# Weight-block sums moved to accumulating DMAs in DRAM, and the GLA gate projection moved to hi/lo F32R matmuls

A Trainium2 kernel in Tile, reviewed for correctness before it was run.

## The reference

~~~python
import jax, jax.numpy as jnp
from jax import lax
import numpy as np
D_MODEL = 1024
BATCH = 1
SEQ = 1024
DEPTH = 1
HGRN_WIDTH = D_MODEL
HGRN_HEADS = 8
HGRN_EXPAND = HGRN_WIDTH // HGRN_HEADS
HGRN_HEAD_V = HGRN_WIDTH // HGRN_HEADS
HGRN_FDIM = HGRN_HEADS * HGRN_EXPAND
GLA_HEADS = 4
GLA_KEY = D_MODEL // 2
GLA_VAL = D_MODEL
GLA_HEAD_K = GLA_KEY // GLA_HEADS
GLA_HEAD_V = GLA_VAL // GLA_HEADS
GLA_GATE_RANK = 16
GLA_GATE_TAU = 16.0
N_BRANCH = 2
CHUNK = 64
EPS = 1e-6
F_FLOOR = 1e-20
IN_SPLITS = (HGRN_FDIM, HGRN_FDIM, HGRN_WIDTH, HGRN_WIDTH,
             GLA_KEY, GLA_KEY, GLA_VAL, GLA_VAL,
             GLA_GATE_RANK,
             N_BRANCH * D_MODEL)
D_IN = sum(IN_SPLITS)
IN_OFFSETS = tuple(int(v) for v in np.cumsum(IN_SPLITS)[:-1])
kernel_name = "hybrid_hgrn2_gla_adaln"
def rms_norm(x, w):
    xf = x.astype(jnp.float32)
    y = xf * lax.rsqrt(jnp.mean(xf * xf, axis=-1, keepdims=True) + EPS)
    return (y * w.astype(jnp.float32)).astype(x.dtype)
def chunked_gated_linear_attention(q, k, v, log_a, scale):
    B, T, H, K = q.shape
    V = v.shape[-1]
    n = T // CHUNK
    f32 = jnp.float32
    def to_chunks(t):
        return t.astype(f32).reshape(B, n, CHUNK, H, t.shape[-1]).transpose(1, 0, 3, 2, 4)
    qc, kc, vc, gc = to_chunks(q * scale), to_chunks(k), to_chunks(v), to_chunks(log_a)
    causal = jnp.tril(jnp.ones((CHUNK, CHUNK), dtype=bool))[:, :, None]
    def step(S, inp):
        qi, ki, vi, gi = inp
        b = jnp.cumsum(gi, axis=2)
        o_inter = jnp.einsum('bhck,bhkv->bhcv', qi * jnp.exp(b), S)
        diff = b[:, :, :, None, :] - b[:, :, None, :, :]
        decay = jnp.where(causal, jnp.exp(jnp.minimum(diff, 0.0)), 0.0)
        scores = jnp.einsum('bhtk,bhsk,bhtsk->bhts', qi, ki, decay)
        o_intra = jnp.einsum('bhts,bhsv->bhtv', scores, vi)
        b_last = b[:, :, -1:, :]
        S_new = S * jnp.exp(b_last[:, :, 0, :])[..., None] + jnp.einsum(
            'bhsk,bhsv->bhkv', ki * jnp.exp(b_last - b), vi)
        return S_new, o_inter + o_intra
    S0 = jnp.zeros((B, H, K, V), f32)
    _, o = lax.scan(step, S0, (qc, kc, vc, gc))
    return o.transpose(1, 0, 3, 2, 4).reshape(B, T, H, V).astype(v.dtype)
def hgrn2_branch(hq, hf, hi, hz, lb, norm_w):
    B, T, _ = hq.shape
    q = jax.nn.silu(hq).reshape(B, T, HGRN_HEADS, HGRN_EXPAND)
    fr = hf.astype(jnp.float32).reshape(B, T, HGRN_HEADS, HGRN_EXPAND)
    lb = jnp.clip(lb.astype(jnp.float32), 0.0, 1.0).reshape(HGRN_HEADS, HGRN_EXPAND)
    f = lb + (1.0 - lb) * jax.nn.sigmoid(fr)
    log_f = jnp.log(jnp.maximum(f, F_FLOOR))
    k = (1.0 - lb) * jax.nn.sigmoid(-fr)
    v = hi.reshape(B, T, HGRN_HEADS, HGRN_HEAD_V)
    o = chunked_gated_linear_attention(q, k, v, log_f, 1.0)
    o = rms_norm(o.reshape(B, T, HGRN_WIDTH), norm_w)
    return o * jax.nn.silu(hz)
def gla_branch(gq, gk, gv, gz, ga, alpha_w, alpha_b, norm_w):
    B, T, _ = gq.shape
    q = gq.reshape(B, T, GLA_HEADS, GLA_HEAD_K)
    k = gk.reshape(B, T, GLA_HEADS, GLA_HEAD_K)
    v = gv.reshape(B, T, GLA_HEADS, GLA_HEAD_V)
    log_a = jax.nn.log_sigmoid((ga @ alpha_w + alpha_b).astype(jnp.float32)) / GLA_GATE_TAU
    log_a = log_a.reshape(B, T, GLA_HEADS, GLA_HEAD_K)
    o = chunked_gated_linear_attention(q, k, v, log_a, GLA_HEAD_K ** -0.5)
    o = rms_norm(o, norm_w)
    return o.reshape(B, T, GLA_VAL) * jax.nn.silu(gz)
def setup_inputs(seed: int = 0) -> dict:
    key = jax.random.key(seed)
    ks = jax.random.split(key, 16)
    f32 = jnp.float32
    nrm = lambda k, shape, s: jax.random.normal(k, shape, f32) * s
    return {
        "x": nrm(ks[0], (BATCH, SEQ, D_MODEL), 1.0),
        "c": nrm(ks[1], (BATCH, D_MODEL), 1.0),
        "ada_w": nrm(ks[2], (DEPTH, D_MODEL, 3 * D_MODEL), 0.5 * D_MODEL ** -0.5),
        "ada_b": nrm(ks[3], (DEPTH, 3 * D_MODEL), 0.01),
        "norm_w": 1.0 + nrm(ks[4], (DEPTH, D_MODEL), 0.02),
        "w_in": nrm(ks[5], (DEPTH, D_MODEL, D_IN), D_MODEL ** -0.5),
        "hgrn_lb_logits": nrm(ks[6], (DEPTH, HGRN_FDIM), 0.5),
        "hgrn_norm_w": 1.0 + nrm(ks[7], (DEPTH, HGRN_WIDTH), 0.02),
        "gla_alpha_w": nrm(ks[8], (DEPTH, GLA_GATE_RANK, GLA_KEY), GLA_GATE_RANK ** -0.5),
        "gla_alpha_b": nrm(ks[9], (DEPTH, GLA_KEY), 0.1),
        "gla_norm_w": 1.0 + nrm(ks[10], (DEPTH, GLA_HEAD_V), 0.02),
        "w_branch": nrm(ks[11], (DEPTH, N_BRANCH, HGRN_WIDTH, D_MODEL), HGRN_WIDTH ** -0.5),
        "w_out": nrm(ks[12], (DEPTH, D_MODEL, D_MODEL), D_MODEL ** -0.5),
        "final_norm_w": 1.0 + nrm(ks[13], (D_MODEL,), 0.02),
    }
def reference(x, c, ada_w, ada_b, norm_w, w_in, hgrn_lb_logits, hgrn_norm_w, gla_alpha_w,
              gla_alpha_b, gla_norm_w, w_branch, w_out, final_norm_w):
    B, T, _ = x.shape
    c_act = jax.nn.silu(c)
    p = jax.nn.softmax(hgrn_lb_logits.astype(jnp.float32), axis=0)
    lb_all = jnp.cumsum(p, axis=0) - p[0:1]
    for l in range(DEPTH):
        mod = c_act @ ada_w[l] + ada_b[l]
        shift, scale, gate = jnp.split(mod, 3, axis=-1)
        h = rms_norm(x, norm_w[l]) * (1.0 + scale[:, None, :]) + shift[:, None, :]
        proj = h @ w_in[l]
        hq, hf, hi, hz, gq, gk, gv, gz, ga, mg = jnp.split(proj, IN_OFFSETS, axis=-1)
        y_h = hgrn2_branch(hq, hf, hi, hz, lb_all[l], hgrn_norm_w[l])
        y_g = gla_branch(gq, gk, gv, gz, ga, gla_alpha_w[l], gla_alpha_b[l], gla_norm_w[l])
        u_h = y_h @ w_branch[l, 0]
        u_g = y_g @ w_branch[l, 1]
        mg = jax.nn.sigmoid(mg.reshape(B, T, N_BRANCH, D_MODEL))
        merged = mg[:, :, 0] * u_h + mg[:, :, 1] * u_g
        x = x + gate[:, None, :] * (merged @ w_out[l])
    return rms_norm(x, final_norm_w)
_drawn_inputs = setup_inputs
def setup_inputs(seed=0):
    import zlib
    import numpy as np
    out = dict(_drawn_inputs(seed))
    spreads = {}
    factors = {'ada_b': 8.0,
     'norm_w': 8.0,
     'hgrn_norm_w': 8.0,
     'gla_alpha_b': 8.0,
     'gla_norm_w': 8.0,
     'final_norm_w': 2.741}
    for name, (base, spread) in spreads.items():
        noise = np.random.default_rng([zlib.crc32(name.encode()), seed]).standard_normal(out[name].shape)
        drawn = base * np.exp(spread * noise) if base else spread * noise
        out[name] = __import__('jax').numpy.asarray(drawn.astype(out[name].dtype))
    for name, factor in factors.items():
        out[name] = (out[name] * factor).astype(out[name].dtype)
    return out
~~~

## The kernel before

This version passed the check below.

Parts that the change does not touch are left out, as marked.

~~~python
import heapq
from collections import deque
from contextlib import ExitStack
import concourse.bass as bass
import concourse.tile as tile
from concourse import mybir
from concourse.masks import make_identity
from concourse._compat import with_exitstack
F32 = mybir.dt.float32
F32R = mybir.dt.float32r
I32 = mybir.dt.int32
AF = mybir.ActivationFunctionType
ALU = mybir.AluOpType
P = 128
D = 1024
T = 1024
KT = D // P
NCH = T // P
EPS = 1e-6
F_FLOOR = 1e-20
TAU = 16.0
C_HQ, C_HF, C_HI, C_HZ = 0, 1024, 2048, 3072
C_GQ, C_GK, C_GV, C_GZ, C_GA, C_MG = 4096, 4608, 5120, 6144, 7168, 7184
N_SLOTS = 46
EVICT_FIRST = 300
PACE, PACE_H = 1.08, 1.15
PRODUCTS = (1, 2, 5, 3, 6, 7, 4)
SUMS = {5: 0, 6: 1, 3: 2, 7: 3}
OUT_PRODUCTS = (1, 5, 3, 6, 7, 2, 4)
class Slots:
# ... lines 31 to 37 left out
    def get(self, shape, dtype=F32):
        i = heapq.heappop(self.free_list)[-1]
        self.serial += 1
        t = self.pool.tile([P] + list(shape), dtype, tag=f"s{i}", name=f"b{self.serial}")
        self.owner[id(t)] = (i, t)
        return t
    def free(self, *tiles, sent=False):
        for t in tiles:
            self.freed += 1
            heapq.heappush(self.free_list, (self.now + (self.behind if sent else 0), self.freed, self.owner.pop(id(t))[0]))
class Halves:
    def __init__(self, slots):
        self.slots, self.open, self.owner = slots, deque(), {}
    def get(self):
# ... lines 52 to 58 left out
        return v
    def free(self, *views, sent=False):
        for v in views:
            v, left = self.owner.pop(id(v))
# ... lines 63 to 76 left out
):
# ... lines 78 to 80 left out
    cp = ctx.enter_context(tc.tile_pool(name="const", bufs=1))
    sp = ctx.enter_context(tc.tile_pool(name="slots", bufs=1))
    dp = ctx.enter_context(tc.tile_pool(name="dram", bufs=1, space=bass.MemoryType.DRAM))
    ps_d = ctx.enter_context(tc.tile_pool(name="ps_d", bufs=2, space=bass.MemoryType.PSUM))
    ps_s = ctx.enter_context(tc.tile_pool(name="ps_s", bufs=1, space=bass.MemoryType.PSUM))
    ps_m = ctx.enter_context(tc.tile_pool(name="ps_m", bufs=2, space=bass.MemoryType.PSUM))
    S = Slots(sp, N_SLOTS)
    Q = Halves(S)
    cnt = [0]
    def dtile():
        cnt[0] += 1
        return ps_d.tile([P, T], F32, tag="d", name=f"pd{cnt[0]}")
    def mtile():
        cnt[0] += 1
        return ps_m.tile([P, 512], F32, tag="m", name=f"pm{cnt[0]}")
    sc_ps = ps_s.tile([P, T], F32, name="sc_ps")
    ident = cp.tile([P, P], F32, name="ident")
    make_identity(nc, ident)
    ones = cp.tile([P, P], F32, name="ones")
    nc.gpsimd.memset(ones, 1.0)
    eps_t = cp.tile([P, 1], F32, name="eps_t")
    nc.gpsimd.memset(eps_t, EPS)
    one_t = ones[:, 0:1]
    cs32 = cp.tile([P, KT, 32], F32, name="cs32")
    nc.gpsimd.memset(cs32, 0.0)
    ones_r = cp.tile([P, P], F32R, name="ones_r")
    nc.gpsimd.tensor_copy(ones_r, ones)
    R_C, R_SH, R_SC, R_NW = 0, 8, 16, 24
    R_LB, R_HN, R_AB, R_GN = 32, 40, 48, 52
    rows_c = cp.tile([8, P], F32, name="rows_c")
    rows_a = cp.tile([24, P], F32, name="rows_a")
    rows_b = cp.tile([22, P], F32, name="rows_b")
    vec = cp.tile([P, 54], F32, name="vec")
# ... lines 114 to 136 left out
    cs = cp.tile([P, KT], F32, name="cs")
    nc.scalar.activation(cs, vec[:, R_C:R_C + 8], AF.Sigmoid)
    warm = cp.tile([P, 1], F32, name="warm")
# ... lines 140 to 142 left out
    def acts(name):
        return [[dp.tile([P, T], F32, name=f"{name}{half}{i}") for i in range(4)] for half in range(2)]
    h_d, yg_d, yh_d = acts("h"), acts("yg"), acts("yh")
    scT = cp.tile([P, NCH, P], F32, name="scT")
    blk = cp.tile([P, NCH, 32], F32, name="blk")
    xb = cp.tile([P, 32, 80], F32, name="xb")
    scT_f = scT.rearrange("p c t -> p (c t)")
    xb_f = xb.rearrange("p b c -> p (b c)")
    h_hi = [S.get([T], F32R) for _ in range(KT)]
    h_lo = [S.get([T], F32R) for _ in range(KT)]
    hT = {}
    ssx = cp.tile([P, NCH], F32, name="ssx")
    rsx = cp.tile([P, NCH], F32, name="rsx")
    modv = cp.tile([P, 2, KT], F32, name="modv")
    amul = cp.tile([P, KT], F32, name="amul")
    def split(src, hi=None, lo=None):
        if hi is None:
            hi = S.get(list(src.shape[1:]), F32R)
            lo = S.get(list(src.shape[1:]), F32R)
        nc.scalar.copy(hi, src)
        nc.vector.tensor_sub(lo, src, hi.bitcast(F32))
        return hi, lo
    held = tc.keep_in_program_order
    def pinned_split(src, hi=None, lo=None):
        if hi is None:
            hi, lo = (S.get(list(src.shape[1:]), F32R) for _ in range(2))
        held(nc.scalar.copy(hi, src))
        nc.vector.tensor_sub(lo, src, hi.bitcast(F32))
        return hi, lo
    def square_x(t, xt):
        acc, r = ssx[:, t:t + 1], rsx[:, t:t + 1]
        junk = S.get([D])
        nc.scalar.activation(junk, xt, AF.Square, accum_out=acc)
        S.free(junk)
        nc.scalar.activation(r, acc, AF.Sqrt, bias=eps_t, scale=1.0 / D)
    def scale_x(t, xt):
        r = rsx[:, t:t + 1]
        nc.vector.reciprocal(r, r)
        nc.vector.tensor_scalar_mul(xt, xt, r)
    turned = {}
    def keep_busy(n):
        for _ in range(n):
            nc.tensor.matmul(sc_ps[:, 512:640], ones, ident, start=True, stop=True)
    def turn_x(half, xs, d):
        if d % 2 == 0:
            hT[half, d // 2] = S.get([2, 512])
        turned[half, d] = mtile()
        for i in range(4):
            nc.tensor.transpose(turned[half, d][:, i * P:(i + 1) * P], xs[i][:, d * P:(d + 1) * P], ident)
        if d == KT - 1:
            S.free(*xs)
    def copy_x(half, d):
        nc.scalar.copy(hT[half, d // 2][:, d % 2, :], turned.pop((half, d)))
    def transpose_x(half, xs, d):
        turn_x(half, xs, d)
        copy_x(half, d)
    def make_h(half, d):
        b = hT[half, d // 2][:, d % 2, :]
        sl = slice(half * 512, half * 512 + 512)
        nc.scalar.activation(b, b, AF.Identity, bias=modv[:, 0, d:d + 1], scale=amul[:, d:d + 1])
        split(b, h_hi[d][:, sl], h_lo[d][:, sl])
    def store_h(half):
        for i in range(4):
# ... lines 206 to 254 left out
    NG = 6
# ... lines 256 to 265 left out
    def load_wg(k):
        if k in (3, 4):
            raws[k] = S.get([T])
        else:
            raws[k] = xb_f[:, (k % 5 % 3) * 768:(k % 5 % 3) * 768 + 768]
        nc.sync.dma_start(raws[k][:, 0:NG * P], w_in[0, k * P:(k + 1) * P, C_GQ:C_GQ + NG * P])
    def wg_parts(k):
        return ((raws[k][:, 0:512], wa_hi[k // 2][:, k % 2, :], wa_lo[k // 2][:, k % 2, :]),
                (raws[k][:, 512:768], wb_hi[k // 4][:, k % 4, :], wb_lo[k // 4][:, k % 4, :]))
    def prep_hi(k):
        for raw, hi, _ in wg_parts(k):
            nc.scalar.copy(hi, raw)
    def prep_lo(k):
        for raw, hi, lo in wg_parts(k):
            nc.vector.tensor_sub(lo, raw, hi.bitcast(F32))
        raw = raws.pop(k)
        if k in (3, 4):
            S.free(raw)
    def prep_wg(k):
        prep_hi(k)
        prep_lo(k)
    g_state = {}
    wga = cp.tile([P, KT, 16], F32, name="wga")
    nc.gpsimd.dma_start(wga, w_in[0, :, C_GA:C_GA + 16].rearrange("(k p) f -> p k f", p=P))
    def qk_out(f, half, ps):
        dst = Q.get()
        if f < 4:
            nc.vector.tensor_scalar_mul(dst, ps, P ** -0.5)
        else:
            nc.vector.tensor_copy(dst, ps)
        nc.gpsimd.dma_start(qk_d[f][:, half * 512:half * 512 + 512], dst)
        Q.free(dst, sent=True)
    def make_ga(half):
        pg = mtile()
        nc.vector.memset(pg, 0.0)
        for r in range(2):
            for j in range(4):
                d = r * 4 + j
                nc.tensor.matmul(pg[32 * j:32 * j + 16, :], wga[:, d, :], hT[half, d // 2][:, d % 2, :],
                                 start=(r == 0), stop=(r == 1))
        nc.scalar.copy(ga4[:, half * 512:half * 512 + 512], pg)
        if half == 0:
            S.free(*[hT[half, i] for i in range(4)])
    acc0 = [dtile(), dtile()]
    accs = [acc0[f // 2][:, (f % 2) * 512:(f % 2) * 512 + 512] for f in range(4)]
    accs += [sc_ps[:, 0:512], sc_ps[:, 512:1024]]
    def product(half, d, f, n):
        a, b = ((0, h_hi), (0, h_lo), (1, h_hi))[n]
        nc.tensor.matmul(accs[f], wg(a, d, f), b[d][:, half * 512:half * 512 + 512],
                         start=(d == 0 and n == 0), stop=(d == KT - 1 and n == 2))
    def products(d, ns):
        for n in ns:
            for f in range(NG):
# ... lines 319 to 329 left out
    keep_busy(6)
    hT[0, 0] = S.get([2, 512])
    turned[0, 0] = mtile()
    for i in range(4):
# ... lines 334 to 337 left out
        scale_x(i, x_t[i])
        nc.tensor.transpose(turned[0, 0][:, i * P:(i + 1) * P], x_t[i][:, 0:P], ident)
        keep_busy((4, 4, 3, 0)[i])
        if i == 2:
# ... lines 342 to 346 left out
    for bi, (d0, nd) in enumerate(blocks):
# ... lines 348 to 380 left out
        else:
            late = x_t2 if bi == 3 else ()
            for i, xt in enumerate(late[:2]):
                square_x(4 + i, xt)
                scale_x(4 + i, xt)
            products(d0, (0, 1))
            if bi > 1:
                transpose_x(0, x_t, nxt[0])
            for i, xt in enumerate(late[2:]):
                square_x(6 + i, xt)
            mm_mod(bi + 1)
# ... lines 392 to 396 left out
            if bi == 1:
                prep_hi(3)
            for i, xt in enumerate(late[2:]):
                scale_x(6 + i, xt)
            products(d0 + 1, (1, 2))
        if bi == 0:
            load_wg(5)
        elif bi == 1:
            load_mod(4)
            x_t2.extend(load_x(t) for t in range(4, 6))
    products(KT - 1, (0,))
    for d in range(2):
        transpose_x(1, x_t2, d)
    for f in range(NG):
        for n in (1, 2):
            product(0, KT - 1, f, n)
    make_h(1, 0)
    ga4, aw4 = S.get([T]), S.get([512])
    nc.gpsimd.memset(aw4, 0.0)
    for j in range(4):
        nc.gpsimd.dma_start(aw4[32 * j:32 * j + 16, :], alpha_w[0])
    store_h(0)
    make_ga(0)
    qk_d = [dp.tile([P, T], F32, name=f"qk{f}") for f in range(NG)]
    for f in range(NG):
        qk_out(f, 0, accs[f])
        if f == 2:
            make_h(1, 1)
    order.close()
    def first_group():
        for d in range(KT):
            if d + 2 < KT:
                transpose_x(1, x_t2, d + 2)
                make_h(1, d + 2)
            if d == KT - 3:
                store_h(1)
            for f in range(NG):
                for n in range(3):
                    product(1, d, f, n)
                if d == KT - 1:
                    qk_out(f, 1, accs[f])
                if f % 2:
                    yield
        S.free(*wa_hi, *wa_lo, *wb_hi, *wb_lo)
    lb = cp.tile([P, 8], F32, name="lb")
    oml = cp.tile([P, 8], F32, name="oml")
    lmx = cp.tile([P, 8], F32, name="lmx")
    lsm = cp.tile([P, 8], F32, name="lsm")
    def lower_bound():
# ... lines 446 to 454 left out
        nc.vector.tensor_scalar(lb, lb, 0.0, 1.0, ALU.max, ALU.min)
        nc.vector.tensor_scalar(oml, lb, -1.0, 1.0, ALU.mult, ALU.add)
    eye32 = cp.tile([P, 32], F32, name="eye32")
    nc.gpsimd.tensor_add(eye32, ident[:, 0:32], ident[:, 32:64])
    nc.gpsimd.tensor_add(eye32, eye32, ident[:, 64:96])
    nc.gpsimd.tensor_add(eye32, eye32, ident[:, 96:128])
# ... lines 461 to 465 left out
    SRC = (0, 1, 0, 2, 0, 1)
    masks = {}
    for n in (1, 4):
        m = cp.tile([P, 8 // n, 6, n], F32, name=f"mask{n}")
# ... lines 470 to 475 left out
    m = cp.tile([P, 1, 16], F32, name="mask16")
# ... lines 477 to 482 left out
    tots = [cp.tile([P, 376], F32, name=f"tot{i}") for i in range(2)]
# ... lines 484 to 508 left out
    class Feat:
        raws, parts, more = 1, 2, 0
        def calls(self, u):
            return u >= 3 and u % 2
        def __init__(self, src, rhs, done, w=P):
            self.src, self.rhs, self.done, self.w = src, rhs, done, w
        def load(self):
# ... lines 516 to 525 left out
    def attention(q, k, f, v, V, post, early, lead=3):
# ... lines 527 to 531 left out
        TT = nc.vector.tensor_tensor
        M = ALU.mult
        def bc(ap, shape):
            return ap.to_broadcast([P] + shape)
        q4, f4, k4 = (z.rearrange("p (b g r) -> p b g r", g=8, r=4) for z in (q, f, k))
        X = xb[:, :, 32:80].rearrange("p b (g s) -> p b g s", s=6)
# ... lines 538 to 566 left out
        X = xf.rearrange("p (g s n) -> p g s n", s=6, n=4)
# ... lines 568 to 702 left out
    class Stream:
# ... lines 704 to 725 left out
        def go(self, loads=2, preps=1):
            n = len(self.jobs)
            for i, job in enumerate(self.jobs):
                self.ahead(i, loads + 2 * job.more, 0)
                for u, _ in enumerate(job.run()):
                    if job.calls(u):
                        self.ahead(i, loads + 2 * job.more, preps + (job.more if u else 0))
# ... lines 733 to 735 left out
        def weave(self, units):
            self.units += units
            S.now = self.units
            for track in (self.side, self.back):
                if not track:
                    continue
                entry = track[0]
                if self.units < entry[3]:
                    continue
                entry[1] -= units * entry[2]
                while entry[1] <= 0:
                    try:
                        entry[1] += next(entry[0])
                    except StopIteration:
                        track.popleft()
                        break
    stream = Stream()
    J = stream.jobs
    alphas = {}
    def put_act(acts, d, y):
        for half in range(2):
            nc.gpsimd.dma_start(acts[half][d // 2][:, d % 2 * 512:d % 2 * 512 + 512], y[:, half * 512:half * 512 + 512])
        S.free(y, sent=True)
    def alpha_half(half):
        if half == 0:
            lower_bound()
            alphas.update((h, S.get([T])) for h in range(2))
        z, m = S.get([2, 512]), S.get([2, 512])
        sl = slice(half * 512, half * 512 + 512)
        for h in range(2):
            pz = mtile()
            nc.tensor.matmul(pz, aw4[:, h * P:(h + 1) * P], ga4[:, sl], start=True, stop=True)
            nc.scalar.activation(z[:, h, :], pz, AF.Identity, bias=vec[:, R_AB + h:R_AB + h + 1])
        yield
        nc.vector.tensor_scalar_min(m, z, 0.0)
        nc.vector.scalar_tensor_tensor(z, m, 2.0, z, ALU.mult, ALU.subtract)
        yield
        nc.scalar.activation(z, z, AF.Exp)
        nc.scalar.activation(z, z, AF.Ln, bias=one_t)
        yield
        nc.vector.tensor_sub(m, m, z)
        yield
        for h in range(2):
            nc.scalar.activation(alphas[h][:, sl], m[:, h, :], AF.Exp, scale=1.0 / TAU)
        S.free(z, m)
    def alpha_side(pair):
        zs = {}
        while len(S.free_list) < 6:
            yield 1
        for h in pair:
            zb = zs[h] = S.get([T])
            for th in range(2):
                pz = mtile()
                nc.tensor.matmul(pz, aw4[:, h * P:(h + 1) * P], ga4[:, th * 512:(th + 1) * 512],
                                 start=True, stop=True)
                nc.scalar.activation(zb[:, th * 512:(th + 1) * 512], pz, AF.Identity,
                                     bias=vec[:, R_AB + h:R_AB + h + 1])
            yield 2
        S.free(ga4, aw4)
        for h in pair:
            m = alphas[h] = S.get([T])
            nc.vector.tensor_scalar_min(m, zs[h], 0.0)
            nc.vector.scalar_tensor_tensor(zs[h], m, 2.0, zs[h], ALU.mult, ALU.subtract)
            yield 2
        for h in pair:
# ... lines 801 to 806 left out
        for h in pair:
            nc.scalar.activation(alphas[h], alphas[h], AF.Exp, scale=1.0 / TAU)
            S.free(zs[h])
        yield 3
# ... lines 811 to 817 left out
    def inverse_root(dst, sq, n):
        hi, lo = split(sq)
        yield 2
        for half in range(2):
            sl = slice(half * 512, half * 512 + 512)
            pn = mtile()
            nc.tensor.matmul(pn, ones_r, hi[:, sl], start=True, stop=False)
# ... lines 825 to 862 left out
    k3_d = dp.tile([P, T], F32, name="k3")
# ... lines 864 to 880 left out
    def start_side(gen, wait=1, pace=PACE):
        stream.side.append([gen, 0, pace, stream.units + wait])
    gla_k, gla_z = {}, {}
    for h in range(4):
# ... lines 885 to 932 left out
    def hgrn_attention(h):
# ... lines 934 to 955 left out
        if h == 7:
            yield 2
            rst = S.get([T])
            yield from inverse_root(rst, ssq[0], D)
            S.free(ssq[0])
            rst_h[0] = rst
    hgrn = []
    for h in range(8):
        hgrn.append(Feat(col(C_HQ + h * P), rhs_h, hq_done(h)))
        def f_done(ps, h=h):
            hf_done(h)(ps)
            start_side(hgrn_attention(h), 5, PACE_H)
        hgrn.append(Feat(col(C_HF + h * P), rhs_h, f_done))
        hgrn.append(Feat(col(C_HZ + h * P), rhs_h, silu_done(h_state, ("z", h))))
    sso = cp.tile([P, NCH, 2], F32, name="sso")
    rso = cp.tile([P, NCH], F32, name="rso")
    xr = [None] * NCH
    fnw = [None]
    def part_of(acts, kh, half, kk):
        return acts[half][kh * 2 + kk]
    def new_factors(acts, name):
        f = {}
        for p, kh, half in ((1, 0, 0), (2, 1, 0), (3, 1, 1)):
            f[p] = [part_of(acts, kh, half, kk) for kk in range(2)]
        for p in (1, 2, 3, 5, 6, 7, 4):
            if p not in f:
                f[p] = [dp.tile([P, T], F32, name=f"{name}{p}{kk}") for kk in range(2)]
        return f
    f_x = new_factors(h_d, "fx")
    def branch(n, d):
        return w_branch[0, n, :, d * P:(d + 2) * P]
    sources = [[col(C_MG + n * D + d * P, 2 * P) for d in range(0, 8, 2)] for n in (1, 0)]
    sources += [[branch(n, d) for d in range(0, 8, 2)] for n in (1, 0)]
    w_sums = [[[dp.tile([P, T], F32, name=f"ws{b}{j}{i}") for i in range(4)] for j in range(2)] for b in range(4)]
    summed_up = set()
    paused = [False]
    def load_blocks(b, i):
        src = sources[b][i]
        x = [S.get([4, 2, P]) for _ in range(2)]
        for kh in range(2):
            nc.sync.dma_start(x[kh].rearrange("p k a f -> p k (a f)"),
                              src[kh * 512:(kh + 1) * 512, :].rearrange("(k p) f -> p k f", p=P))
        return x
    def weight_sums(b, i, x1, x2):
        s1, s2 = S.get([2, 4, P]), S.get([2, 4, P])
        parts = {5: s1[:, 0], 6: s1[:, 1], 3: s2[:, 0], 7: s2[:, 1]}
        add = nc.vector.tensor_add
        held(add(parts[7], x1[:, :, 0], x1[:, :, 1]))
        yield 1
        held(add(parts[5], x1[:, :, 1], x2[:, :, 1]))
        yield 1
        held(add(parts[6], parts[7], x2[:, :, 1]))
        yield 1
        held(add(parts[3], parts[6], x2[:, :, 0]))
        for p, q in SUMS.items():
            nc.gpsimd.dma_start(w_sums[b][i // 2][q][:, i % 2 * 512:i % 2 * 512 + 512],
                                parts[p].rearrange("p k f -> p (k f)"))
        S.free(x1, x2)
        S.free(s1, s2, sent=True)
        summed_up.add((b, i))
    def prepare():
        todo = [(b, i) for b in range(4) for i in range(4)]
        blocks_of = {}
        for n in range(len(todo) + 1):
            while n < len(todo) and (len(S.free_list) < 11 or paused[0]):
                yield 1
            if n < len(todo):
                blocks_of[n] = load_blocks(*todo[n])
            if n:
                yield from weight_sums(*todo[n - 1], *blocks_of.pop(n - 1))
            yield 7
    H = {}
    raw_f, raw_w, wt = {}, {}, {}
    GROUPS = [(b, p) for b in range(4) for p in PRODUCTS]
    BUILT = [g for g in GROUPS if g[0] != 1]
    X_OF = {1: (0, 0), 2: (1, 0), 4: (1, 1)}
    BANK = {1: "a", 2: "a", 5: "e", 3: "e", 6: "b", 7: "b", 4: "b"}
    quads = {}
    acts_of = {2: yg_d, 3: yh_d}
    QUAD = {1: "11", 2: "21", 3: "22", 5: "11", 6: "22", 7: "12", 4: "21"}
    outs = [None] * 4
    def fetch_factor(g):
        b, p = g
        raw_f[g] = [S.get([T]) for _ in range(2)]
        for kk in range(2):
            nc.sync.dma_start(raw_f[g][kk], f_x[p][kk])
    def load_quad(b, z):
        quads[b, z] = [S.get([T]) for _ in range(2)]
        for kk in range(2):
            nc.sync.dma_start(quads[b, z][kk], part_of(acts_of[b], int(z[0]) - 1, int(z[1]) - 1, kk))
    def scale_quad(b, z):
        half = int(z[1]) - 1
        rst = rst_h[0][:, half * 512:half * 512 + 512].unsqueeze(1).to_broadcast([P, 2, 512])
        for t in quads[b, z]:
# ... lines 1050 to 1056 left out
    def build(g):
        b, p = g
        H[g] = []
        for part in range(2):
            H[g].append([S.get([2, 512], F32R) for _ in range(2)])
        srcs = raw_f.pop(g) if b < 2 else quads[b, QUAD[p]]
        for kk, src in enumerate(srcs):
            hi, lo = (z[kk].rearrange("p a t -> p (a t)") for z in H[g])
            if p == 3:
                nc.scalar.activation(hi, src, AF.Copy, scale=-1.0)
                nc.vector.scalar_tensor_tensor(lo, src, -1.0, hi.bitcast(F32), ALU.mult, ALU.subtract)
            else:
                nc.scalar.copy(hi, src)
                nc.vector.tensor_sub(lo, src, hi.bitcast(F32))
            if b < 2:
                S.free(src)
        if b >= 2 and p in (7, 4):
            drop_quad(b, QUAD[p])
    def load_duo(b, p, j):
        t = raw_w[b, p, j] = S.get([2, 512])
        if p in SUMS:
            assert {(b, 2 * j), (b, 2 * j + 1)} <= summed_up
            nc.sync.dma_start(t.rearrange("p a f -> p (a f)"), w_sums[b][j][SUMS[p]])
        else:
            kh, f = X_OF[p]
            for a in range(2):
                nc.sync.dma_start(t[:, a, :].rearrange("p (k f) -> p k f", k=4),
                                  sources[b][2 * j + a][kh * 512:(kh + 1) * 512, f * P:(f + 1) * P].rearrange(
                                      "(k p) f -> p k f", p=P))
    def prep_duo(*duo):
        t = raw_w.pop(duo)
        hi, lo = S.get([2, 512], F32R), S.get([2, 512], F32R)
        nc.scalar.copy(hi, t)
        nc.vector.tensor_sub(lo, t, hi.bitcast(F32))
        S.free(t)
        wt[duo] = (hi, lo)
    class Banks:
        def __init__(self):
            self.free_list = deque()
        def lend(self, views):
            self.free_list.extendleft(views)
        def get(self):
            return self.free_list.popleft()
        def free(self, v):
            self.free_list.append(v)
    R = Banks()
    class Pair:
        def __init__(self, b, i):
            self.b, self.i = b, i
            self.bank, self.snap = {}, {}
        def snap_of(self, key, scale=1.0):
            t = Q.get()
            if scale == 1.0:
                nc.scalar.copy(t, self.bank[key])
            else:
                nc.scalar.activation(t, self.bank[key], AF.Copy, scale=scale)
            return t
        def seed(self):
# ... lines 1115 to 1161 left out
    DUOS = [(b, p, j) for b, p in GROUPS for j in range(2)]
# ... lines 1163 to 1192 left out
    gate1_d = [dp.tile([P, T], F32, name=f"gate1_{d}") for d in range(8)]
# ... lines 1194 to 1229 left out
    w4_d = {p: [dp.tile([P, T], F32, name=f"wo{p}{kk}") for kk in range(2)] for p in OUT_PRODUCTS}
    w_rows = w_out[0].rearrange("(i two p) c -> two p i c", two=2, p=P)
    wy, w4_raw, W4 = {}, {}, {}
    def load_wy(kk):
        for kh in range(2):
            for f in range(2):
                t = wy[kh, f] = S.get([2, 512])
                nc.sync.dma_start(t, w_rows[kh][:, 2 * kk:2 * kk + 2, f * 512:f * 512 + 512])
    def keep_wy(p, kk, kh, f):
        nc.gpsimd.dma_start(w4_d[p][kk], wy[kh, f].rearrange("p a f -> p (a f)"))
    def gate_wy(kk, n):
# ... lines 1241 to 1440 left out
    def begin():
        fetch_factor(GROUPS[0])
        ahead(0, 2, 0)
    def begin_2():
        build(GROUPS[0])
        fetch_factor(GROUPS[1])
        ahead(0, 4, 1)
    V_COLS = (C_GV, C_HI)
    v_d = [dp.tile([T, D], F32, name=f"v{s}") for s in range(2)]
    vs_d = {p: [dp.tile([P, T], F32, name=f"vs{p}{kk}") for kk in range(2)] for p in SUMS}
    summed_v = set()
    W_AT = {1: (0, 0), 2: (1, 0), 5: (0, 1), 3: (1, 0), 6: (0, 1), 7: (0, 0), 4: (1, 1)}
    RAW_X = {1: (0, 0), 2: (1, 0), 3: (1, 1)}
    wq, xq = {}, {}
    def w_block(s, kh, f, kk):
        r = kh * 512 + kk * 256
        return w_in2[r:r + 256, V_COLS[s] + f * 512:V_COLS[s] + f * 512 + 512].rearrange("(a p) f -> p a f", p=P)
    def load_wq(*at_):
        wq[at_] = [S.get([2, 512]) for _ in range(2)]
        for kk in range(2):
            nc.sync.dma_start(wq[at_][kk], w_block(0, *at_, kk))
    def load_xq(kh):
        xq[f"{kh + 1}1"] = [S.get([2, 512]) for _ in range(2)]
        for kk in range(2):
            nc.sync.dma_start(xq[f"{kh + 1}1"][kk].rearrange("p a t -> p (a t)"), part_of(h_d, kh, 0, kk))
    def make_factor(p, kk):
        dst, x, y = {5: ("11", "12", "11"), 7: ("12", "12", "22"), 6: ("22", "22", "11"), 4: ("21", "21", "22")}[p]
        held(nc.vector.tensor_sub(xq[dst][kk], xq[x][kk], xq[y][kk]))
        nc.gpsimd.dma_start(f_x[p][kk], xq[dst][kk].rearrange("p a t -> p (a t)"))
    def v_sums():
        add = nc.vector.tensor_add
        for kk in range(2):
            while len(S.free_list) < 9:
                yield 1
            y = {}
            for at_ in ((0, 1), (1, 1), (0, 0), (1, 0)):
                y[at_] = S.get([2, 512])
                nc.sync.dma_start(y[at_], w_block(1, *at_, kk))
            yield 9
            e = S.get([2, 512])
            held(add(e, y[0, 1], y[1, 1]))
            yield 2
            held(add(y[0, 0], y[0, 0], y[0, 1]))
            yield 2
            held(add(y[0, 1], y[0, 0], y[1, 1]))
            yield 2
            held(nc.vector.scalar_tensor_tensor(y[1, 0], y[0, 1], -1.0, y[1, 0], ALU.mult, ALU.subtract))
            for p, t in ((5, e), (7, y[0, 0]), (6, y[0, 1]), (3, y[1, 0])):
                nc.gpsimd.dma_start(vs_d[p][kk], t.rearrange("p a f -> p (a f)"))
            S.free(y[1, 1])
            S.free(e, y[0, 0], y[0, 1], y[1, 0], sent=True)
            summed_v.add(kk)
            yield 2
    class Vstage:
        def __init__(self, s):
            self.s = s
            self.bank = None
            self.snap = {}
        def start(self):
            pair = [dtile() for _ in range(2)]
            self.bank = [pair[i // 2][:, i % 2 * 512:i % 2 * 512 + 512] for i in range(4)]
        def take(self, i, scale=1.0):
            t = Q.get()
            if scale == 1.0:
                nc.scalar.copy(t, self.bank[i])
            else:
                nc.scalar.activation(t, self.bank[i], AF.Copy, scale=scale)
            return t
        def put(self, i, f, half, t):
            r = (half * 4 + i) * P
            nc.gpsimd.dma_start(v_d[self.s][r:r + P, f * 512:f * 512 + 512], t)
            Q.free(t, sent=True)
        def after(self, p, i):
            bank, snap = self.bank[i], self.snap
# ... lines 1515 to 1520 left out
            elif p == 3:
                snap[3, i] = self.take(i)
                nc.scalar.copy(bank, snap[1, i])
                Q.free(snap.pop((1, i)))
            elif p == 6:
                t = snap.pop((3, i))
                nc.vector.scalar_tensor_tensor(t, bank, -1.0, t, ALU.mult, ALU.subtract)
                self.put(i, 0, 1, t)
            elif p == 7:
# ... lines 1530 to 1534 left out
    class Vjob:
        more = 1
        def __init__(self, stage, p, kk):
            self.stage, self.p, self.kk = stage, p, kk
            self.begins = None
            self.parts = 2 if p in RAW_X else 4
            self.raws = (1 if p in RAW_X else 2) if stage.s else 2 * len(first_loads.get((p, kk), ())) - 4
        def calls(self, u):
            return u in (0, 2)
        def load(self):
            s, p, kk = self.stage.s, self.p, self.kk
            if s == 0:
                for f in first_loads.get((p, kk), ()):
                    f()
                return
            self.w_raw = S.get([2, 512])
            if p in SUMS:
                assert kk in summed_v
                nc.sync.dma_start(self.w_raw.rearrange("p a f -> p (a f)"), vs_d[p][kk])
            else:
                nc.sync.dma_start(self.w_raw, w_block(s, *W_AT[p], kk))
            if p not in RAW_X:
                self.x_raw = S.get([2, 512])
                nc.sync.dma_start(self.x_raw.rearrange("p a t -> p (a t)"), f_x[p][kk])
        def prep(self):
            s, p, kk = self.stage.s, self.p, self.kk
            add = nc.vector.tensor_add
            if s:
                self.w = pinned_split(self.w_raw)
                S.free(self.w_raw)
                if p not in RAW_X:
                    self.x = pinned_split(self.x_raw)
                    S.free(self.x_raw)
                return
            if p == 2:
                make_factor(5, kk)
                make_factor(7, kk)
            elif p == 5:
                held(add(wq[0, 0][kk], wq[0, 0][kk], wq[0, 1][kk]))
                held(add(wq[0, 1][kk], wq[0, 1][kk], wq[1, 1][kk]))
            elif p == 3:
                held(add(wq[0, 1][kk], wq[0, 0][kk], wq[1, 1][kk]))
                nc.vector.scalar_tensor_tensor(wq[1, 0][kk], wq[0, 1][kk], -1.0, wq[1, 0][kk], ALU.mult, ALU.subtract)
            raw = wq[W_AT[p]][kk]
            self.w = pinned_split(raw)
            if p in (3, 6, 7, 4):
                S.free(raw)
            if p == 3:
                make_factor(6, kk)
                S.free(xq["11"][kk], sent=True)
            elif p == 7:
                make_factor(4, kk)
                S.free(xq["22"][kk], sent=True)
            if p not in RAW_X:
                x = xq[QUAD[p]][kk]
                self.x = pinned_split(x)
                if p in (7, 4):
                    S.free(x, sent=True)
        def x_part(self, a, i):
            if self.p in RAW_X:
                kh, half = RAW_X[self.p]
                sl = slice(half * 512 + i * P, half * 512 + i * P + P)
                d = kh * 4 + self.kk * 2 + a
                return h_hi[d][:, sl], h_lo[d][:, sl]
            return tuple(z[:, a, i * P:(i + 1) * P] for z in self.x)
        def run(self):
# ... lines 1601 to 1616 left out
            S.free(*self.w)
            if p not in RAW_X:
                S.free(*self.x)
    first_loads = {(2, 0): [lambda: load_xq(0)],
# ... lines 1621 to 1627 left out
    def pause(on):
        paused[0] = on
    vjobs[1][0].begins = lambda: pause(True)
    vjobs[1][12].begins = lambda: pause(False)
    J.extend(vjobs[0])
    for h in range(3):
        if h == 2:
            J.append(gla_k[2])
        J.extend(gla_z[h, vh] for vh in range(2))
    J.append(gla_k[3])
    J.extend(vjobs[1])
    J.extend(gla_z[3, vh] for vh in range(2))
    J.extend(hgrn)
    def front():
        alpha = [alpha_half(half) for half in range(2)]
        for i, _ in enumerate(first_group()):
            if i < 10 and i % 2 == 0:
                next(alpha[0], None)
            if i == 15:
                make_ga(1)
                load_wq(0, 0)
                load_wq(1, 0)
            elif i in (16, 17, 18, 20, 22):
                next(alpha[1], None)
            elif i == 19:
                stream.ahead(0, 0, 0)
        for n, z in enumerate(("12", "22")):
            xq[z] = [hT[1, 2 * n + kk] for kk in range(2)]
        stream.back.append([alpha_side((2, 3)), 72, 1, 0])
        stream.back.append([v_sums(), 2, 1, 0])
        stream.back.append([prepare(), 4, 1, 0])
        stream.back.append([gate_side(), 4, 1, 0])
    stream.hooks[2, 0] = begin
    stream.hooks[1, 4] = begin_2
    front()
    stream.go()
    S.free(*h_hi, *h_lo)
    lent = [dtile() for _ in range(2)]
    R.lend([pd[:, i * 512:i * 512 + 512] for pd in lent[::-1] for i in range(2)])
    last_stages()
    out_stage()
_INS = ['x', 'c', 'ada_w', 'ada_b', 'norm_w', 'w_in', 'hgrn_lb_logits', 'hgrn_norm_w',
        'gla_alpha_w', 'gla_alpha_b', 'gla_norm_w', 'w_branch', 'w_out', 'final_norm_w']
_OUTS = [((1, 1024, 1024), 'float32')]
def kernel(**inputs):
    import numpy as _np
    import concourse.bacc as _bacc
    import concourse.tile as _tile
    from concourse import mybir as _mybir
    from concourse.bass_utils import run_bass_kernel_spmd as _run
    nc = _bacc.Bacc("TRN2", target_bir_lowering=False, num_devices=1)
    arrays, args = {}, []
    for name in _INS:
        a = _np.ascontiguousarray(inputs[name])
        arrays[f"in_{name}_dram"] = a
        args.append(nc.dram_tensor(f"in_{name}_dram", a.shape, _mybir.dt.from_np(a.dtype), kind="ExternalInput").ap())
    for i, (shape, dtype) in enumerate(_OUTS):
        dt = _mybir.dt.from_np(_np.dtype(dtype))
        args.append(nc.dram_tensor(f"out_{i}_dram", shape, dt, kind="ExternalOutput").ap())
    with _tile.TileContext(nc) as tc:
        hybrid_trunk_kernel(tc, *args)
    r = _run(nc, [arrays], core_ids=[0])
    got = tuple(r.results[0][f"out_{i}_dram"] for i in range(len(_OUTS)))
    return got[0]
~~~

## The change

The sums of weight blocks needed by the seven-product block multiplications are built directly in DRAM. A copy starts each sum and `accum_op=ALU.add` DMAs on the GpSimd queue add the rest, which frees SBUF slots and VectorE time. The one sum that must be negative is negated later, when it is split, by `minus_split`. The rank-16 gate activations are computed twice side by side in each 32-row strip, and one copy is turned into the F32R high part and the other into the remainder. Two F32R matmuls against the split alpha weights then replace the fp32 one.

~~~diff
--- before.py
+++ after.py
@@ -168,8 +168,13 @@
             hi, lo = (S.get(list(src.shape[1:]), F32R) for _ in range(2))
         held(nc.scalar.copy(hi, src))
         nc.vector.tensor_sub(lo, src, hi.bitcast(F32))
         return hi, lo
+    def minus_split(src):
+        hi, lo = (S.get(list(src.shape[1:]), F32R) for _ in range(2))
+        held(nc.scalar.activation(hi, src, AF.Copy, scale=-1.0))
+        nc.vector.scalar_tensor_tensor(lo, src, -1.0, hi.bitcast(F32), ALU.mult, ALU.subtract)
+        return hi, lo
     def square_x(t, xt):
         acc, r = ssx[:, t:t + 1], rsx[:, t:t + 1]
         junk = S.get([D])
         nc.scalar.activation(junk, xt, AF.Square, accum_out=acc)
@@ -284,10 +289,12 @@
     def prep_wg(k):
         prep_hi(k)
         prep_lo(k)
     g_state = {}
-    wga = cp.tile([P, KT, 16], F32, name="wga")
-    nc.gpsimd.dma_start(wga, w_in[0, :, C_GA:C_GA + 16].rearrange("(k p) f -> p k f", p=P))
+    for z in range(2):
+        nc.gpsimd.dma_start(blk[:, :, 16 * z:16 * z + 16],
+                            w_in[0, :, C_GA:C_GA + 16].rearrange("(k p) f -> p k f", p=P))
+    odd16, sign16 = cp.tile([P, 1], F32, name="odd16"), cp.tile([P, 1], F32, name="sign16")
     def qk_out(f, half, ps):
         dst = Q.get()
         if f < 4:
             nc.vector.tensor_scalar_mul(dst, ps, P ** -0.5)
@@ -296,17 +303,25 @@
         nc.gpsimd.dma_start(qk_d[f][:, half * 512:half * 512 + 512], dst)
         Q.free(dst, sent=True)
     def make_ga(half):
         pg = mtile()
-        nc.vector.memset(pg, 0.0)
+        sl = slice(half * 512, half * 512 + 512)
         for r in range(2):
             for j in range(4):
                 d = r * 4 + j
-                nc.tensor.matmul(pg[32 * j:32 * j + 16, :], wga[:, d, :], hT[half, d // 2][:, d % 2, :],
-                                 start=(r == 0), stop=(r == 1))
-        nc.scalar.copy(ga4[:, half * 512:half * 512 + 512], pg)
+                nc.tensor.matmul(pg[32 * j:32 * j + 32, :], blk[:, d, :],
+                                 hT[half, d // 2][:, d % 2, :], start=(r == 0), stop=(r == 1))
+        hi, g = S.get([512], F32R), S.get([512])
+        nc.scalar.copy(hi, pg)
+        nc.scalar.activation(g, pg, AF.Copy, scale=odd16)
         if half == 0:
             S.free(*[hT[half, i] for i in range(4)])
+        yield
+        nc.vector.scalar_tensor_tensor(ga4[:, sl], hi.bitcast(F32), sign16, g, ALU.mult, ALU.add)
+        S.free(hi, g)
+    def mm_alpha(pz, h, sl):
+        for n in range(2):
+            nc.tensor.matmul(pz, aw4[:, n, h * P:h * P + P], ga4[:, sl], start=(n == 0), stop=(n == 1))
     acc0 = [dtile(), dtile()]
     accs = [acc0[f // 2][:, (f % 2) * 512:(f % 2) * 512 + 512] for f in range(4)]
     accs += [sc_ps[:, 0:512], sc_ps[:, 512:1024]]
     def product(half, d, f, n):
@@ -410,19 +425,22 @@
     for f in range(NG):
         for n in (1, 2):
             product(0, KT - 1, f, n)
     make_h(1, 0)
-    ga4, aw4 = S.get([T]), S.get([512])
-    nc.gpsimd.memset(aw4, 0.0)
-    for j in range(4):
-        nc.gpsimd.dma_start(aw4[32 * j:32 * j + 16, :], alpha_w[0])
+    ga4, aw4, aw_raw = S.get([T], F32R), S.get([2, 512], F32R), S.get([512])
+    for j in range(8):
+        nc.gpsimd.dma_start(aw_raw[16 * j:16 * j + 16, :], alpha_w[0])
+    nc.vector.reduce_sum(odd16, ident.rearrange("p (j z f) -> p z j f", z=2, f=16)[:, 1], axis=mybir.AxisListType.XY)
+    nc.vector.tensor_scalar(sign16, odd16, -2.0, 1.0, ALU.mult, ALU.add)
     store_h(0)
-    make_ga(0)
+    ga_parts = make_ga(0)
+    next(ga_parts)
     qk_d = [dp.tile([P, T], F32, name=f"qk{f}") for f in range(NG)]
     for f in range(NG):
         qk_out(f, 0, accs[f])
         if f == 2:
             make_h(1, 1)
+    next(ga_parts, None)
     order.close()
     def first_group():
         for d in range(KT):
             if d + 2 < KT:
@@ -758,14 +776,16 @@
         S.free(y, sent=True)
     def alpha_half(half):
         if half == 0:
             lower_bound()
+            split(aw_raw, aw4[:, 0, :], aw4[:, 1, :])
+            S.free(aw_raw)
             alphas.update((h, S.get([T])) for h in range(2))
         z, m = S.get([2, 512]), S.get([2, 512])
         sl = slice(half * 512, half * 512 + 512)
         for h in range(2):
             pz = mtile()
-            nc.tensor.matmul(pz, aw4[:, h * P:(h + 1) * P], ga4[:, sl], start=True, stop=True)
+            mm_alpha(pz, h, sl)
             nc.scalar.activation(z[:, h, :], pz, AF.Identity, bias=vec[:, R_AB + h:R_AB + h + 1])
         yield
         nc.vector.tensor_scalar_min(m, z, 0.0)
         nc.vector.scalar_tensor_tensor(z, m, 2.0, z, ALU.mult, ALU.subtract)
@@ -785,10 +805,9 @@
         for h in pair:
             zb = zs[h] = S.get([T])
             for th in range(2):
                 pz = mtile()
-                nc.tensor.matmul(pz, aw4[:, h * P:(h + 1) * P], ga4[:, th * 512:(th + 1) * 512],
-                                 start=True, stop=True)
+                mm_alpha(pz, h, slice(th * 512, th * 512 + 512))
                 nc.scalar.activation(zb[:, th * 512:(th + 1) * 512], pz, AF.Identity,
                                      bias=vec[:, R_AB + h:R_AB + h + 1])
             yield 2
         S.free(ga4, aw4)
@@ -985,46 +1004,36 @@
     def branch(n, d):
         return w_branch[0, n, :, d * P:(d + 2) * P]
     sources = [[col(C_MG + n * D + d * P, 2 * P) for d in range(0, 8, 2)] for n in (1, 0)]
     sources += [[branch(n, d) for d in range(0, 8, 2)] for n in (1, 0)]
-    w_sums = [[[dp.tile([P, T], F32, name=f"ws{b}{j}{i}") for i in range(4)] for j in range(2)] for b in range(4)]
+    w_sums = [{p: dp.tile([P, 4, 512], F32, name=f"ws{b}{p}") for p in SUMS} for b in range(4)]
     summed_up = set()
     paused = [False]
-    def load_blocks(b, i):
-        src = sources[b][i]
-        x = [S.get([4, 2, P]) for _ in range(2)]
-        for kh in range(2):
-            nc.sync.dma_start(x[kh].rearrange("p k a f -> p k (a f)"),
-                              src[kh * 512:(kh + 1) * 512, :].rearrange("(k p) f -> p k f", p=P))
-        return x
-    def weight_sums(b, i, x1, x2):
-        s1, s2 = S.get([2, 4, P]), S.get([2, 4, P])
-        parts = {5: s1[:, 0], 6: s1[:, 1], 3: s2[:, 0], 7: s2[:, 1]}
-        add = nc.vector.tensor_add
-        held(add(parts[7], x1[:, :, 0], x1[:, :, 1]))
-        yield 1
-        held(add(parts[5], x1[:, :, 1], x2[:, :, 1]))
-        yield 1
-        held(add(parts[6], parts[7], x2[:, :, 1]))
-        yield 1
-        held(add(parts[3], parts[6], x2[:, :, 0]))
-        for p, q in SUMS.items():
-            nc.gpsimd.dma_start(w_sums[b][i // 2][q][:, i % 2 * 512:i % 2 * 512 + 512],
-                                parts[p].rearrange("p k f -> p (k f)"))
-        S.free(x1, x2)
-        S.free(s1, s2, sent=True)
-        summed_up.add((b, i))
+    CHAIN = ((7, (0, 0)), (5, (0, 1)), (7, (0, 1)), (5, (1, 1)), (6, 7), (6, (1, 1)), (3, 6), (3, (1, 0)))
     def prepare():
-        todo = [(b, i) for b in range(4) for i in range(4)]
-        blocks_of = {}
-        for n in range(len(todo) + 1):
-            while n < len(todo) and (len(S.free_list) < 11 or paused[0]):
-                yield 1
-            if n < len(todo):
-                blocks_of[n] = load_blocks(*todo[n])
-            if n:
-                yield from weight_sums(*todo[n - 1], *blocks_of.pop(n - 1))
-            yield 7
+        for b in range(4):
+            def block(kh, a, b=b):
+                src = sources[b]
+                return [src[i][kh * 512:kh * 512 + 512, a * P:a * P + P] for i in range(4)]
+            done = set()
+            for p, src in CHAIN:
+                while paused[0]:
+                    yield 1
+                first = p not in done
+                done.add(p)
+                if isinstance(src, int):
+                    held(nc.gpsimd.dma_start(w_sums[b][p], w_sums[b][src]))
+                else:
+                    for i, x in enumerate(block(*src)):
+                        x = x.rearrange("(k p) f -> p k f", p=P)
+                        y = w_sums[b][p][:, i].rearrange("p (k f) -> p k f", f=P)
+                        if first:
+                            held(nc.gpsimd.dma_start(y, x))
+                        else:
+                            held(nc.gpsimd.dma_start(y, x, accum_op=ALU.add))
+                        yield 1
+                yield 4
+            summed_up.add(b)
     H = {}
     raw_f, raw_w, wt = {}, {}, {}
     GROUPS = [(b, p) for b in range(4) for p in PRODUCTS]
     BUILT = [g for g in GROUPS if g[0] != 1]
@@ -1074,10 +1083,10 @@
             drop_quad(b, QUAD[p])
     def load_duo(b, p, j):
         t = raw_w[b, p, j] = S.get([2, 512])
         if p in SUMS:
-            assert {(b, 2 * j), (b, 2 * j + 1)} <= summed_up
-            nc.sync.dma_start(t.rearrange("p a f -> p (a f)"), w_sums[b][j][SUMS[p]])
+            assert b in summed_up
+            nc.sync.dma_start(t, w_sums[b][p][:, 2 * j:2 * j + 2])
         else:
             kh, f = X_OF[p]
             for a in range(2):
                 nc.sync.dma_start(t[:, a, :].rearrange("p (k f) -> p k f", k=4),
@@ -1446,9 +1455,9 @@
         fetch_factor(GROUPS[1])
         ahead(0, 4, 1)
     V_COLS = (C_GV, C_HI)
     v_d = [dp.tile([T, D], F32, name=f"v{s}") for s in range(2)]
-    vs_d = {p: [dp.tile([P, T], F32, name=f"vs{p}{kk}") for kk in range(2)] for p in SUMS}
+    vs_d = {p: [dp.tile([P, 2, 512], F32, name=f"vs{p}{kk}") for kk in range(2)] for p in SUMS}
     summed_v = set()
     W_AT = {1: (0, 0), 2: (1, 0), 5: (0, 1), 3: (1, 0), 6: (0, 1), 7: (0, 0), 4: (1, 1)}
     RAW_X = {1: (0, 0), 2: (1, 0), 3: (1, 1)}
     wq, xq = {}, {}
@@ -1467,31 +1476,26 @@
         dst, x, y = {5: ("11", "12", "11"), 7: ("12", "12", "22"), 6: ("22", "22", "11"), 4: ("21", "21", "22")}[p]
         held(nc.vector.tensor_sub(xq[dst][kk], xq[x][kk], xq[y][kk]))
         nc.gpsimd.dma_start(f_x[p][kk], xq[dst][kk].rearrange("p a t -> p (a t)"))
     def v_sums():
-        add = nc.vector.tensor_add
+        done = set()
+        for p, src in CHAIN:
+            first = p not in done
+            done.add(p)
+            for kk in range(2):
+                if isinstance(src, int):
+                    x = vs_d[src][kk]
+                else:
+                    x = w_block(1, *src, kk)
+                y = vs_d[p][kk]
+                if first:
+                    held(nc.gpsimd.dma_start(y, x))
+                else:
+                    held(nc.gpsimd.dma_start(y, x, accum_op=ALU.add))
+                yield 3
         for kk in range(2):
-            while len(S.free_list) < 9:
-                yield 1
-            y = {}
-            for at_ in ((0, 1), (1, 1), (0, 0), (1, 0)):
-                y[at_] = S.get([2, 512])
-                nc.sync.dma_start(y[at_], w_block(1, *at_, kk))
-            yield 9
-            e = S.get([2, 512])
-            held(add(e, y[0, 1], y[1, 1]))
-            yield 2
-            held(add(y[0, 0], y[0, 0], y[0, 1]))
-            yield 2
-            held(add(y[0, 1], y[0, 0], y[1, 1]))
-            yield 2
-            held(nc.vector.scalar_tensor_tensor(y[1, 0], y[0, 1], -1.0, y[1, 0], ALU.mult, ALU.subtract))
-            for p, t in ((5, e), (7, y[0, 0]), (6, y[0, 1]), (3, y[1, 0])):
-                nc.gpsimd.dma_start(vs_d[p][kk], t.rearrange("p a f -> p (a f)"))
-            S.free(y[1, 1])
-            S.free(e, y[0, 0], y[0, 1], y[1, 0], sent=True)
             summed_v.add(kk)
-            yield 2
+        yield 2
     class Vstage:
         def __init__(self, s):
             self.s = s
             self.bank = None
@@ -1549,9 +1553,9 @@
                 return
             self.w_raw = S.get([2, 512])
             if p in SUMS:
                 assert kk in summed_v
-                nc.sync.dma_start(self.w_raw.rearrange("p a f -> p (a f)"), vs_d[p][kk])
+                nc.sync.dma_start(self.w_raw, vs_d[p][kk])
             else:
                 nc.sync.dma_start(self.w_raw, w_block(s, *W_AT[p], kk))
             if p not in RAW_X:
                 self.x_raw = S.get([2, 512])
@@ -1559,9 +1563,9 @@
         def prep(self):
             s, p, kk = self.stage.s, self.p, self.kk
             add = nc.vector.tensor_add
             if s:
-                self.w = pinned_split(self.w_raw)
+                self.w = minus_split(self.w_raw) if p == 3 else pinned_split(self.w_raw)
                 S.free(self.w_raw)
                 if p not in RAW_X:
                     self.x = pinned_split(self.x_raw)
                     S.free(self.x_raw)
@@ -1643,19 +1647,20 @@
         for i, _ in enumerate(first_group()):
             if i < 10 and i % 2 == 0:
                 next(alpha[0], None)
             if i == 15:
-                make_ga(1)
+                for _ in make_ga(1):
+                    pass
                 load_wq(0, 0)
                 load_wq(1, 0)
             elif i in (16, 17, 18, 20, 22):
                 next(alpha[1], None)
             elif i == 19:
                 stream.ahead(0, 0, 0)
         for n, z in enumerate(("12", "22")):
             xq[z] = [hT[1, 2 * n + kk] for kk in range(2)]
-        stream.back.append([alpha_side((2, 3)), 72, 1, 0])
         stream.back.append([v_sums(), 2, 1, 0])
+        stream.back.append([alpha_side((2, 3)), 20, 1, 0])
         stream.back.append([prepare(), 4, 1, 0])
         stream.back.append([gate_side(), 4, 1, 0])
     stream.hooks[2, 0] = begin
     stream.hooks[1, 4] = begin_2
~~~

## The check

The check is the build for the chip, then a run in the instruction-level simulator with its race detector on. The run must end, and the outputs must be finite and agree with the reference within bounds. The ways it can end:

A. it passes
B. a data race: two accesses to the same memory (SBUF, PSUM or DRAM) that nothing orders, a PSUM bank conflict among them
C. a semaphore race: a wait that different increments can meet, or an increment or clear that is not ordered with a wait and can change what the wait sees
D. deadlock or hang: instructions wait on each other for ever, whether the build finds the cycle, the simulator stops, or the run times out
E. NaN or inf turns up in an output or on the way
F. wrong values: finite, but they differ from the reference by more than the check allows
G. a read of memory that was never written or still holds another tile's data, or an access out of bounds
H. the build refuses the kernel: no space, an operand or instruction that the hardware rules do not allow, or a check of the builder such as low-precision accumulation
I. the chip stops the program with an error

## The review, before the run

**Accumulating DMAs (largest new risk).** Every `w_sums[b][p]` and `vs_d[p][kk]` is written by a plain copy, then by `dma_start(y, x, accum_op=ALU.add)`. The skill page on DMA says an accumulate reads its destination and writes it later, so each needs the completion of the one before.
- These are pool tiles, and each accumulate writes bytes that the previous DMA wrote. Tile therefore sees a write-after-write and emits the wait.
- The four slices `[:, i]` are disjoint.
- The copies `(6, 7)` and `(3, 6)` read a tile whose last add comes earlier in `CHAIN`, so they are read-after-write.
- The issuer is GpSimd, which accumulation requires. Both sides are fp32, so there is no cast.
- A Pool wait depends only on earlier DMAs, so no cycle forms.

**Chain algebra.** The old code had 7=(0,0)+(0,1), 5=(0,1)+(1,1), 6=7+(1,1) and 3=6+(1,0).
- `CHAIN` gives the same four sums in the same order of additions.
- For V, the old 3 was `-y[0,1] - y[1,0]`. The DRAM sum is now positive, and `minus_split` makes hi = -src and lo = -src - hi.
- It is applied only for `s` = 1 and `p == 3`. Stage 0 still negates in `wq`.
- Branch factors keep their own sign in `build`.

**Layout.** `w_sums[b][p][:, i]` holds (k f) for block i, and the load takes `[:, 2 * j:2 * j + 2]` into `[2, 512]`. This matches the old `[j][q]` halves.

**Gate projection.** `blk` is [128, 8, 32] and both 16-column halves are loaded.
- Each matmul writes a whole 32-row quadrant, so `pg` is fully written without the memset.
- `start=(r == 0)` clears only its own quadrant.
- `odd16` sums identity columns with z=1, giving 1 on odd groups of 16. `sign16` is 1 or -1.
- Even rows give hi·1+0. Odd rows give -hi+pg, which is the remainder.
- `aw_raw` holds `alpha_w` in all eight 16-row groups, so `mm_alpha` sums (aw_hi+aw_lo)(ga_hi+ga_lo) over four partial sums. All four cross products are present.

**Generator conversion.** `next(ga_parts)` emits the matmuls and ScalarE reads, and `next(ga_parts, None)` emits the `ga4` write before `first_group`. The second half is exhausted by `for _ in make_ga(1)`. `split(aw_raw, ...)` precedes the first `mm_alpha`.

**Reuse of `blk`.** The visible tile is shared with later work, presumably attention. Attention is started from the stream, after `make_ga(1)` at i == 15. Tile orders any later write behind these reads. A setup write to `blk` in an unshown line would spoil half 1, but nothing visible suggests one.

**Slots (46).** At `make_ga(0)` the visible live set is 16 for h, 12 for weights, 4 for `hT[0]`, 1 for `hT[1]`, 4 for `x_t2`, 3 for ga4/aw4/aw_raw and 2 for hi/g, which is 42. `hT[0]` then returns four before the `Q` halves are taken. At i == 15 it is about 38 before `load_wq`. The later peak equals the old one. `v_sums` and `prepare` now take none.

**Background pacing.**
- `v_sums` takes 2+48+2 = 52 units, and `alpha_side` then waits 20. It starts near 72, as before.
- `summed_v` fills earlier than it did.
- `prepare` takes 6·8+2·4 = 56 units per b, 224 in all, against about 170 before. It starts about 35 units earlier and no longer waits for slots.
- A late finish would trip `assert b in summed_up` at build. The total number of stream units is not visible.

**Legality.** `AF.Copy` with a `[P,1]` scale is ordinary. The XY reduce is fp32 into `[P,1]`. F32R operands come from instructions that write F32R. Removing `wga` saves more than the two new vectors cost.

**Least trust.** The DRAM accumulate path, both its legality and its ordering, followed by the `summed_up` pacing.

Chances: A 77%, B 6%, C 1%, D 2%, E 1%, F 4%, G 2%, H 6%, I 1%.
Forecast: A

## The result

The version passed the check. It also gave the right result on a Trainium2 chip.

## Which parts matter

Each of these was run through the same check:

- the change without its part at lines 1450 to 1553 (from `vs_d = {p: [dp.tile([P, T], F32, name=f"vs{p}{kk}") for kk in range(2)`) of the kernel before: gave wrong values ("output 0 (1, 1024, 1024): relative error 6.146e-01 (under 2e-2 is asked for); farthest at (0, 636, 528): -15.031415939331055 for 11.291401863098145")

## Why

The version passed the simulator check and gave the right result on a chip. One run with a part left out was made, and it settles the sign of V sum 3.

**The sign of sum 3, decided by the run.** In stage 1, the old `v_sums` stored this sum already negated: `scalar_tensor_tensor(y[1, 0], y[0, 1], -1.0, y[1, 0], ALU.mult, ALU.subtract)` gives -y[0,1] - y[1,0].
- The new chain `(3, 6), (3, (1, 0))` can only copy and add, so DRAM holds the positive sum. The minus moves to `self.w = minus_split(self.w_raw) if p == 3 else pinned_split(self.w_raw)`.
- The left-out part spans lines 1450 to 1553 and so covers the `vs_d` shape, `v_sums` and the load. The `prep` line lies after it, so `minus_split` stayed.
- Sum 3 was then negated twice, and the run gave relative error 6.146e-01.
- The farthest element, row 636, is in the second half of the sequence. That fits the visible `p == 6` branch, which feeds the snapshot taken after product 3 into `self.put(i, 0, 1, t)`, that is half 1.
- The mirror slip, the new chain with a plain `pinned_split`, would drop the minus. It was not run.

**Why the other sums need no such change.** The old `weight_sums` left `parts[3]` positive, and `build` negates the factor when `p == 3`. V stage 0 still negates inside `wq` and is excluded from `minus_split` by `if s:`.

**Accumulating DMAs in DRAM.** The DMA skill page says an accumulate reads its destination and writes it later, and that a wait on the earlier DMA's semaphore is the remedy.
- Every sum is a DRAM pool tile, so each `dma_start(y, x, accum_op=ALU.add)` overlaps a write that Tile has recorded and must wait for it.
- The copies `(6, 7)` and `(3, 6)` read a tile whose last add stands earlier in `CHAIN`.
- The race detector reported nothing. The emitted waits themselves are not shown.
- The DMAs are issued from GpSimd, which that page requires for accumulation. The data is fp32 on both sides.
- Moving `(6, 7)` before `(7, (0, 1))` in `CHAIN` would copy a partial sum and give wrong values (not run).

**The gate projection.** `blk[:, d, :]` is 32 columns wide, so each matmul fills a whole 32-row strip of `pg`. This is why the old `memset` could go.
- `start=(r == 0)` clears only the strip's own quadrant of the bank, and each strip is one quadrant.
- Sixteen columns without the memset would leave unwritten rows for `nc.scalar.copy(hi, pg)` to read (not run).
- On even groups of 16 rows, `sign16` is 1 and `odd16` is 0, so `ga4` gets hi. On odd groups it gets pg - hi.
- `aw_raw` repeats `alpha_w` in all eight groups, so the two matmuls of `mm_alpha` sum all four cross products.

**Pacing.** `prepare` takes 6·(4+4) + 2·4 = 56 units for each b, 224 in all, not counting the units it yields while paused. The assertions `b in summed_up` and `kk in summed_v` held, since the build ended. How much margin they had is not shown.

**Not settled.** No run isolates the gate change, the `w_sums` change or the reordered `stream.back`. Their explanations rest on reading the code and on the pass.

## On a chip

The chip run gave the right result, so for that run the DRAM accumulates and the F32R gate matmuls are confirmed beyond the simulator. The DMA skill page says an accumulate that overlaps another write to the same bytes can lose data, so the design still rests on the waits Tile emits, which are not shown. How often the chip was run is not shown either.

## The review in hindsight

The forecast of A was right. The deciding step was "The DRAM sum is now positive, and `minus_split` makes hi = -src and lo = -src - hi", together with the remark that it applies only for `s` = 1 and `p == 3`. The left-out run confirms that this pairing has to match: with the old negated sum under the new split, the values were wrong by 6.146e-01.

The review put its least trust in the ordering and legality of the DRAM accumulates. It closed the ordering with the write-after-write that Tile records, and the pass agrees.

One flaw is real but did no harm. "The later peak equals the old one" was stated without a count, and the next sentence, that `v_sums` and `prepare` now take no slots, points to a peak no higher than before and perhaps lower. The pacing of `summed_up` was rightly left open, because the total of stream units stands in lines not printed.

## What to carry to other kernels

When a precomputed operand moves to a path that can only copy and add, find where its sign or scale was applied and check that exactly one place applies it now. Do this for each consumer separately, since neighbouring stages may negate the weight, the factor or neither. For chains of accumulating DMAs, check that each step waits for the completion of the one before on the same bytes, as the DMA skill page requires, and that every copy meant to take a finished sum comes after that sum's last add.
